# A change to a kernel

A Trainium2 kernel in raw Bass. Each change is traced through the code before it is run; then its result is given, and at the end why.

## The inputs

From the reference program:

~~~python
D_MODEL = 1024
BATCH = 1
SEQ = 512
DEPTH = 1
CTX_LEN = 256
GRID_W = 64
N_SUBLAYERS = 3
D_FF = 2816
FFN_HALF = 0.5
GLA_HEADS = 4
GLA_DK = 64
GLA_DV = 128
GLA_GATE_RANK = 16
GLA_GATE_NORMALIZER = 16.0
HGRN_HEADS = 4
HGRN_DK = 128
HGRN_DV = 128
GLA_QK = GLA_HEADS * GLA_DK
GLA_V = GLA_HEADS * GLA_DV
HGRN_K = HGRN_HEADS * HGRN_DK
HGRN_V = HGRN_HEADS * HGRN_DV
MIX_WIDTH = GLA_V + HGRN_V
IN_SPLITS = (GLA_QK, GLA_QK, GLA_V, GLA_V, GLA_GATE_RANK, GLA_GATE_RANK, HGRN_K, HGRN_K, HGRN_K, HGRN_V, HGRN_V)
IN_WIDTH = sum(IN_SPLITS)
CHUNK = 32
LN_EPS = 1e-5
NORM_EPS = 1e-6
POS_THETA = 10000.0
DN_ALPHA = (2.0 * DEPTH) ** 0.25
DN_BETA = (8.0 * DEPTH) ** -0.25
kernel_name = "hybrid_gla_hgrn2_dit_layer"
_drawn_inputs = setup_inputs
def setup_inputs(seed: int = 0) -> dict:
    key = jax.random.key(seed)
    ks = jax.random.split(key, 24)
    f32 = jnp.float32
    def w(k, shape, fan_in, scale=1.0):
        return jax.random.normal(k, shape, f32) * (scale * fan_in ** -0.5)
    def noise(k, shape, scale):
        return jax.random.normal(k, shape, f32) * scale
    n_mod = 3 * N_SUBLAYERS
    return {
        "x": jax.random.normal(ks[0], (BATCH, SEQ, D_MODEL), f32),
        "c": jax.random.normal(ks[1], (BATCH, D_MODEL), f32),
        "ctx": jax.random.normal(ks[2], (BATCH, CTX_LEN, D_MODEL), f32),
        "c_ctx": jax.random.normal(ks[3], (D_MODEL,), f32),
        "w_ada": w(ks[4], (DEPTH, D_MODEL, n_mod * D_MODEL), D_MODEL, 0.5),
        "b_ada": noise(ks[5], (DEPTH, n_mod * D_MODEL), 0.02),
        "ln_gain": 1.0 + noise(ks[6], (DEPTH, N_SUBLAYERS, D_MODEL), 0.05),
        "ln_bias": noise(ks[7], (DEPTH, N_SUBLAYERS, D_MODEL), 0.02),
        "ffn1_w_in": w(ks[8], (DEPTH, D_MODEL, 2 * D_FF), D_MODEL),
        "ffn1_w_out": w(ks[9], (DEPTH, D_FF, D_MODEL), D_FF, DN_BETA),
        "w_mix_in": w(ks[10], (DEPTH, D_MODEL, IN_WIDTH), D_MODEL),
        "gla_a2_fwd": w(ks[11], (DEPTH, GLA_GATE_RANK, GLA_QK), GLA_GATE_RANK),
        "gla_a2_bwd": w(ks[12], (DEPTH, GLA_GATE_RANK, GLA_QK), GLA_GATE_RANK),
        "gla_a_bias_fwd": noise(ks[13], (DEPTH, GLA_QK), 0.1),
        "gla_a_bias_bwd": noise(ks[14], (DEPTH, GLA_QK), 0.1),
        "hgrn_lb_logits": noise(ks[15], (2, DEPTH + 1, HGRN_K), 0.1),
        "gla_norm_gain": 1.0 + noise(ks[16], (DEPTH, GLA_DV), 0.05),
        "hgrn_norm_gain": 1.0 + noise(ks[17], (DEPTH, HGRN_DV), 0.05),
        "w_mix_out": w(ks[18], (DEPTH, MIX_WIDTH, D_MODEL), MIX_WIDTH, DN_BETA),
        "ffn2_w_in": w(ks[19], (DEPTH, D_MODEL, 2 * D_FF), D_MODEL),
        "ffn2_w_out": w(ks[20], (DEPTH, D_FF, D_MODEL), D_FF, DN_BETA),
    }
def setup_inputs(seed=0):
    import zlib
    import numpy as np
    out = dict(_drawn_inputs(seed))
    spreads = {}
    factors = {'ctx': 7.275,
     'c_ctx': 8.0,
     'b_ada': 5.222,
     'gla_a2_fwd': 3.587,
     'gla_a_bias_fwd': 8.0,
     'gla_a_bias_bwd': 8.0,
     'hgrn_lb_logits': 8.0,
     'gla_norm_gain': 8.0,
     'hgrn_norm_gain': 8.0}
    for name, (base, spread) in spreads.items():
        noise = np.random.default_rng([zlib.crc32(name.encode()), seed]).standard_normal(out[name].shape)
        drawn = base * np.exp(spread * noise) if base else spread * noise
        out[name] = jnp.asarray(drawn.astype(out[name].dtype))
    for name, factor in factors.items():
        out[name] = (out[name] * factor).astype(out[name].dtype)
    return out
~~~

## The kernel

This version passes the check below. Parts that the changes do not touch are left out, as marked.

~~~python
from contextlib import ExitStack
import concourse.bass as bass
from concourse import mybir
F32 = mybir.dt.float32
F32R = mybir.dt.float32r
I32 = mybir.dt.int32
ALU = mybir.AluOpType
ACT = mybir.ActivationFunctionType
P = 128
D = 1024
KT = D // P
FF = 2816
CTX, SEQ = 256, 512
TOK = CTX + SEQ
TT = TOK // 128
TC, TL = CTX // P, SEQ // P
CHUNK = 32
CPT = P // CHUNK
HALF = 64
NH = SEQ // HALF
W = 512
ALPHA = 2.0 ** 0.25
C_GQ, C_GK, C_GV, C_GG, C_LR = 0, 256, 512, 1024, 1536
C_RQ, C_RFF, C_RFB, C_RI, C_RG = 1568, 2080, 2592, 3104, 3616
R_BADA, R_GBIAS, R_LB, R_GAIN, R_C = 0, 72, 76, 92, 94
N_ROWS = 110
SLOT = 8 * 256
ADA_FIRST, ADA_BLOCKS = 8, 36
# ... lines 29 to 56 left out
JOB = {key: i for i, key in enumerate(JOBS)}
# ... lines 58 to 64 left out
def counted(keys):
    return {key: i for i, key in enumerate(keys)}
def out_keys(tag):
    tiles = TC if tag == "C" else TL
    return [(tag, part, half, i) for part in range(len(FFN_PARTS[tag])) for half in range(2) for i in range(tiles)]
Y = counted(out_keys("L1") + out_keys("C") + [("M", p, half, 2 * p + i) for p in range(2) for half in range(2)
                                              for i in range(2)] + out_keys("L2"))
# ... lines 72 to 78 stand in the diff
STAT = counted([("pre", "lat", 0, i) for i in range(TL)] + [("pre", "ctx", 0, i) for i in range(TC)]
               + [("post", "lat", 0, i) for i in range(TL)] + [("pre", "lat", 1, i) for i in range(TL)]
               + [(what, "ctx", 1 if what == "pre" else 0, i) for i in range(TC) for what in ("post", "pre")]
               + [(what, "lat", 2 if what == "pre" else 1, i) for i in range(TL) for what in ("post", "pre")]
# ... lines 83 to 101 left out
def build(nc, t, out):
    with ExitStack() as ctx:
        def sb(name, shape, dt=F32, where=ctx):
            return where.enter_context(nc.sbuf_tensor(name, shape, dt))
        def sem(name):
            return ctx.enter_context(nc.semaphore(name))
        h_hi = sb("h_hi", [P, KT, TOK], F32R)
        h_lo = sb("h_lo", [P, KT, TOK], F32R)
        xl = sb("xl", [P, TL, D])
        ident = sb("ident", [P, P])
        ones = sb("ones", [P, P])
        cols = sb("cols", [P, N_ROWS])
        mods = sb("mods", [P, 72, 2])
        scale1 = sb("scale1", [P, KT, 2])
# ... lines 116 to 118 left out
        c_cols = sb("c_cols", [P, KT, CHUNK])
        quad_sum = sb("quad_sum", [P, 2])
        stats = sb("stats", [P, 12])
        mv = sb("mv", [P, TL + TC, 2])
        std = sb("std", [P, TL + TC])
        rstd = sb("rstd", [P, TL + TC])
        eps_ln = sb("eps_ln", [P, 1])
        eps_rms = sb("eps_rms", [P, 1])
        smask = sb("smask", [P, SEQ], mybir.dt.bfloat16)
# ... lines 128 to 134 left out
        with ExitStack() as s0:
# ... lines 136 to 140 left out
            gate_b = sb("gate_b", [P, D], F32, s0)
            xn = sb("xn", [P, D], F32, s0)
            hfull0 = sb("hfull", [P, KT, P], F32, s0)
            xc = sb("xc", [P, TC, D], F32, s0)
            glu = sb("glu", [P, 2, W], F32, s0)
            ada_block = sb("ada_block", [P, KT, 256], F32, s0)
            ada_row = sb("ada_row", [P, 256], F32, s0)
# ... lines 148 to 163 stand in the diff
                for s in range(2):
                    dst.append(sb(f"half_{kind}{s}", [P, SLOT // 2], dt, s2))
                    beside.append(sb(f"beside_{kind}{s}", [P, SLOT // 2], F32, s2))
            X0, L, K, EX = (b[:, 0:TOK] for b in beside[0:4])
            CS = [b[:, TOK:TOK + CTX] for b in beside[0:2]]
# ... lines 169 to 184 left out
            SQ = sb("squares", [P, SEQ], F32, s2)
        TAIL, TAILU, KINV, QDEC, QST = zip(set0, set1)
        TAILX = [TAIL[d][:, CTX:TOK] for d in range(2)]
# ... lines 188 to 200 stand in the diff
        def tokens_of(tag):
            return (SEQ, CTX) if tag == "C" else (0, SEQ)
        def hidden_of(tag):
            return {"L1": hid_lat, "C": hid_ctx, "L2": hid_last}[tag]
        def h_cols(q):
            what, _, i = list(PRE)[q]
            c0 = (0 if what == "lat" else SEQ) + i * P
            return slice(c0, c0 + P)
# ... lines 209 to 240 left out
        s_quad = sem("quadrant_sum_ready")
        s_const = sem("constants_loaded")
# ... lines 243 to 249 stand in the diff
        s_done = [sem(f"slot{s}_products_done") for s in range(2)]
        s_ada_first = [sem(f"ada_slot{i}_loaded") for i in range(4)]
        s_ada_loaded = sem("ada_loaded")
        s_ada_done = sem("ada_products_done")
        s_ada_out = sem("ada_evacuated")
        s_ada_row = sem("ada_rows_taken")
        s_ada_turned = sem("ada_rows_turned")
        s_cols_ps = sem("cols_turned")
        s_cols = sem("cols_ready")
# ... lines 259 to 261 left out
        s_scale = sem("scale_ready")
        s_stat = sem("stats_ready")
        s_std = sem("std_ready")
        s_xn = sem("xn_ready")
# ... lines 266 to 275 stand in the diff
        s_gate = sem("gate_rows_ready")
        s_xnew = sem("x_updated")
# ... lines 278 to 359 left out
        def _(sp):
            def load(i):
# ... lines 362 to 367 left out
                if key[1:2] == ("in",):
                    tag, _, part, j = key
                    c0 = (sum(FFN_PARTS[tag][:part]) + j) * P
                    src = w2i if tag == "L2" else w1i
                    dst = raw.rearrange("p (k u c) -> p k u c", u=2, c=P)
                    for u in range(2):
                        sp.dma_start(dst[:, :, u, :], src[:, :, u * FF + c0:u * FF + c0 + P]).then_inc(s_loaded[s], 16)
                    return
                if key[1:2] == ("out",):
# ... lines 377 to 379 left out
                    src, c0, width = (w2o if tag == "L2" else w1o), half * W, W
                elif key[0] == "V":
                    src, k0, kk, c0, width = wmi, 4 * key[2], 4, (C_GV, C_RI)[key[1]], W
                elif key[0] == "LR":
                    src, k0, kk, c0, width = wmi, 0, KT, C_LR, 32
                elif key[0] == "mix":
                    src, k0, kk, c0, width = wmi, 0, KT, mix_column(key[1], key[2]), P
                elif key[0] == "early":
                    src, k0, kk, c0, width = wmo, 2 * key[2], 2, key[1] * W, W
                else:
                    src, k0, kk, c0, width = wmo, 4 * key[3], 4, key[2] * W, W
                dst = raw.rearrange("p (k c) -> p k c", c=width)
                mid = (kk + 1) // 2
                for a, b in ((0, mid), (mid, kk)):
                    sp.dma_start(dst[:, a:b, :], src[:, k0 + a:k0 + b, c0:c0 + width]).then_inc(s_loaded[s], 16)
            def gain_bias(s):
                for dst, name in ((gain_b, "ln_gain"), (bias_b, "ln_bias")):
# ... lines 397 to 431 stand in the diff
                if key == ("L2", "in", 0, 6):
                    sp.wait_ge(s_xnew, POST["lat", 1, TL - 1] + 1)
                    gain_bias(2)
            for i in range(TL):
                sp.wait_ge(s_xnew, POST["lat", 2, i] + 1)
                sp.dma_start(out[i * P:(i + 1) * P, :], xl[:, i, :]).then_inc(s_out, 16)
            sp.wait_ge(s_out, 16 * TL)
# ... lines 439 to 454 stand in the diff
                ada(m)
            nc.gpsimd.memset(eps_ln[:, :], 1e-5).then_inc(s_zero, 1)
            nc.gpsimd.memset(eps_rms[:, :], 1e-6).then_inc(s_zero, 1)
            for d in range(2):
                nc.gpsimd.memset(fq[d][:, :], 1.0).then_inc(s_zero, 1)
# ... lines 460 to 471 stand in the diff
            pool.wait_ge(s_smask, 16)
            nc.gpsimd.memset(smask[:, CHUNK::HALF], 1.0).then_inc(s_zero, 1)
            for m in range(ADA_FIRST, ADA_BLOCKS):
                ada(m)
            pool.wait_ge(s_h, PRE["ctx", 1, TC - 1] + 1)
# ... lines 477 to 483 left out
            def plus_one(g, name):
# ... lines 485 to 487 left out
                nc.gpsimd.tensor_scalar(buf, buf, BIG, 1.0, ALU.min, ALU.add).then_inc(s_sc, 1)
# ... lines 489 to 513 left out
        def _(act):
            def wait_done(i):
                act.wait_ge(s_done[i % 2], i // 2 + 1)
            def split_hi(i):
                if i >= len(JOBS):
                    return
                s, n = i % 2, i // 2
                raw, hi, _ = weights(i)
                act.wait_ge(s_loaded[s], 32 * n + 32)
                if n:
                    act.wait_ge(s_done[s], n)
                if JOBS[i][:2] == ("mo", 0):
                    act.wait_ge(s_tailu, n2(len(GROUPS) - 1, 1))
                nc.scalar.activation(hi, raw, ACT.Copy).then_inc(s_hi[s], 1)
            def std_of(what, stream, s, a, b):
                act.wait_ge(s_stat, STAT[what, stream, s, b - 1] + 1)
                c = stat_col(stream, 0)
                nc.scalar.activation(std[:, c + a:c + b], mv[:, c + a:c + b, 1], ACT.Sqrt, bias=eps_ln[:, :]
                                     ).then_inc(s_std, 1)
            def modulate(q):
                what, s, i = list(PRE)[q]
# ... lines 535 to 541 stand in the diff
                                               scale=scale1[:, k, v:v + 1])
                ins.then_inc(s_mod, 1)
            def high_part(q):
                act.wait_ge(s_mod, q + 1)
                nc.scalar.activation(h_hi[:, :, h_cols(q)], hfull0[:, :, :], ACT.Copy).then_inc(s_hhi, 1)
            def gate_rows(n, tiles_before):
# ... lines 548 to 550 left out
                nc.scalar.activation(gate_b[:, :].rearrange("p (a b) -> p a b", b=W), ps[:, b:b + 2, :], ACT.Copy,
                                     scale=1.0 if n == 2 else 0.5).then_inc(s_gate, 1)
            def ffn(tag):
# ... lines 554 to 556 left out
                for part, tiles in enumerate(FFN_PARTS[tag]):
                    for j in range(tiles):
# ... lines 559 to 562 left out
                        nc.scalar.activation(glu[:, j % 2, 0:n], ps[:, 2 * (j % 2), 0:n], ACT.Silu).then_inc(s_silu, 1)
# ... lines 564 to 572 left out
            def between(tag, b):
# ... lines 574 to 581 left out
                if tag == "C":
# ... lines 583 to 586 left out
                    if b in (15, 17, 19, 21):
                        modulate(PRE["lat", 1, (b - 15) // 2])
                    if b in (16, 18, 20, 22):
                        high_part(PRE["lat", 1, (b - 16) // 2])
                    if b == 24:
# ... lines 592 to 597 stand in the diff
                                 cols[:, R_C:R_C + 16].rearrange("p (v k) -> p v k", v=2), ACT.Silu
                                 ).then_inc(s_silu_c, 1)
# ... lines 600 to 633 stand in the diff
                std_of("post", "ctx", 0, i, i + 1)
                std_of("pre", "ctx", 1, i, i + 1)
                modulate(PRE["ctx", 1, i])
                high_part(PRE["ctx", 1, i])
            nc.scalar.preload_act_table_set("natural_log_exp_and_others")
            def v_tile(v, tile):
# ... lines 640 to 644 left out
                nc.scalar.activation(vtok[:, tile, v * W:(v + 1) * W], ps[:, bank, :], ACT.Copy).then_inc(s_vev, 1)
# ... lines 646 to 654 left out
            nc.scalar.activation(lr[:, 0:CTX], ps[0:32, 1, 0:CTX], ACT.Copy).then_inc(s_lr, 1)
# ... lines 656 to 673 left out
            def gla_abs(g, d):
                act.wait_ge(s_z, Z[g, d] + 1)
                act.wait_ge(s_ld, n2(g, d) - 1)
                bias = cols[:, R_GBIAS + 2 * d + g:R_GBIAS + 2 * d + g + 1]
# ... lines 678 to 852 left out
        def _(dve):
            own = [0]
            def link(ins):
                own[0] += 1
                ins.then_inc(s_own, 1)
                dve.wait_ge(s_own, own[0])
            def wait_done(i):
                dve.wait_ge(s_done[i % 2], i // 2 + 1)
            def split_lo(i):
                if i >= len(JOBS):
                    return
                s, n = i % 2, i // 2
                raw, hi, lo = weights(i)
                dve.wait_ge(s_hi[s], n + 1)
                if JOBS[i][:2] == ("mo", 0):
# ... lines 868 to 877 stand in the diff
            def statistics(what, stream, s, i):
                x, c = x_of(stream, i), stat_col(stream, i)
                for h in range(2):
                    ins = nc.vector.bn_stats(stats[:, 6 * h:6 * h + 6], x[:, h * W:(h + 1) * W])
                link(ins)
                nc.vector.bn_aggr(mv[:, c, :], stats[:, :]).then_inc(s_stat, 1)
                dve.wait_ge(s_stat, STAT[what, stream, s, i] + 1)
            def reciprocal_std(what, stream, s, i):
                c = stat_col(stream, i)
                dve.wait_ge(s_std, STD[what, stream, s, i])
                link(nc.vector.reciprocal(rstd[:, c:c + 1], std[:, c:c + 1]))
# ... lines 889 to 899 stand in the diff
                c, x = stat_col(stream, i), x_of(stream, i)
                dve.wait_ge(s_gb, 32 * (s + 1))
                link(nc.vector.scalar_tensor_tensor(out=x, in0=x, scalar=mv[:, c, 0:1], in1=gain_b[:, :],
                                                    op0=ALU.subtract, op1=ALU.mult))
            def post_scale(stream, s, i):
                c, x = stat_col(stream, i), x_of(stream, i)
                reciprocal_std("post", stream, s, i)
                nc.vector.scalar_tensor_tensor(out=x, in0=x, scalar=rstd[:, c:c + 1], in1=bias_b[:, :],
                                               op0=ALU.mult, op1=ALU.add).then_inc(s_xnew, 1)
                dve.wait_ge(s_xnew, POST[stream, s, i] + 1)
            def add_output(key, gate):
# ... lines 911 to 919 left out
                if part == 0 or tag == "M":
                    ins = nc.vector.scalar_tensor_tensor(out=x, in0=x, scalar=ALPHA, in1=bank, op0=ALU.mult, op1=ALU.add)
                else:
# ... lines 923 to 929 stand in the diff
            def ffn(tag, gate):
                c0, n = tokens_of(tag)
# ... lines 932 to 934 left out
                for part, tiles in enumerate(FFN_PARTS[tag]):
                    for j in range(tiles):
# ... lines 937 to 943 left out
                        nc.vector.tensor_tensor(hf, ps[:, 2 * (j % 2) + 1, 0:n], hf, ALU.mult).then_inc(s_hf, 1)
# ... lines 945 to 965 left out
            def between(tag, b):
                if tag == "L1":
                    if b == 3:
                        dve.wait_ge(s_ctx, 32)
# ... lines 970 to 978 left out
                if tag == "C":
                    if 1 <= b <= 4:
                        if b == 1:
                            dve.wait_ge(s_yev, Y["L1", 1, 1, TL - 1] + 1)
# ... lines 983 to 989 left out
                        scale_of(1)
                    if b in (16, 18, 20, 22):
# ... lines 992 to 1010 stand in the diff
            link(ins)
            nc.vector.tensor_copy(amask[:, :, :], tri[:, :, :]).then_inc(s_tri, 1)
            dve.wait_ge(s_lbe, 1)
            link(nc.vector.tensor_tensor(lb1[:, :, :], ex[:, :, 0, :], ex[:, :, 1, :], ALU.add))
# ... lines 1015 to 1051 stand in the diff
                dve.wait_ge(s_yev, Y["C", 0, 1, TC - 1] + 1)
                statistics("post", "ctx", 0, i)
                post_center("ctx", 0, i)
# ... lines 1055 to 1064 left out
            def forget_plus_one(g, d):
                dve.wait_ge(s_e, FG[g, d] + 1)
                nc.vector.tensor_scalar(X0, X0, BIG, 1.0, ALU.min, ALU.add).then_inc(s_e1, 1)
            def forget(g, d):
                n = GROUPS[g][1]
                dve.wait_ge(s_sig, FG[g, d] + 1)
                nc.vector.tensor_scalar(X0, X0, lb1[:, d, n:n + 1], lb[:, d, n:n + 1], ALU.mult, ALU.add).then_inc(s_f, 1)
# ... lines 1072 to 1074 left out
            def gla_min(g, d):
                dve.wait_ge(s_abs, Z[g, d] + 1)
                dve.wait_ge(s_tail, n2(g, d) - 1)
                bias = cols[:, R_GBIAS + 2 * d + g:R_GBIAS + 2 * d + g + 1]
# ... lines 1079 to 1085 left out
            def scans(g, d):
# ... lines 1087 to 1095 left out
                src, dst = (L[:, 1:CTX][:, ::-1], CS[0][:, 0:CTX - 1][:, ::-1]) if d == 0 else (L[:, 0:CTX - 1], CS[1][:, 1:CTX])
# ... lines 1097 to 1142 left out
            def states(g, d):
# ... lines 1144 to 1146 left out
                for step in range(TL):
# ... lines 1148 to 1150 left out
                    else:
                        tile = order(d)[step - 1]
                        ins = nc.vector.scalar_tensor_tensor(out=St[:, step, :], in0=St[:, step - 1, :],
# ... lines 1154 to 1318 left out
        def _(pe):
# ... lines 1320 to 1323 left out
            def ready(i):
                pe.wait_ge(s_lo[i % 2], i // 2 + 1)
            def project(i, width, c, m, cells, k0=0, k1=KT):
                hi, lo = (x.rearrange("p (k c) -> p k c", c=width) for x in weights(i)[1:])
                for bank, a, n, off in cells:
                    for k in range(k0, k1):
                        ins = product(ps[0:m, bank, off:off + n], hi[:, k, c:c + m], lo[:, k, c:c + m],
# ... lines 1331 to 1355 stand in the diff
                                              xn[:, k * P:(k + 1) * P], ident[:, :])
# ... lines 1357 to 1363 stand in the diff
                    ins = nc.tensor.matmul(ps[:, b + k // 4, (k % 4) * P:(k % 4 + 1) * P], column, ident[:, :],
                                           start=True, stop=True)
# ... lines 1366 to 1376 left out
            def hidden(tag, part, j, a, n, last=True):
                i = JOB[tag, "in", part, j]
                c0 = tokens_of(tag)[0]
                ready(i)
                hidden_free(tag, part, j)
                for u in range(2):
                    ins = project(i, 256, u * P, P, [(2 * (j % 2) + u, c0 + a, n, a)])
                    if u == 0 and ada_of(i) is not None:
                        ada(ada_of(i))
                if ada_of(i) is not None:
                    ada_turn(ada_of(i))
                if last:
                    ins.then_inc(s_done[i % 2], 1)
# ... lines 1390 to 1409 left out
                                    if tag == "L1" and part == 0 and tile == 0:
# ... lines 1411 to 1441 left out
            def between(tag, b):
                if tag == "L1":
                    if b in (5, 6):
                        turn(PRE["ctx", 0, b - 5])
                    if b == 8:
                        pe.wait_ge(s_mod, PRE["ctx", 0, TC - 1] + 1)
                        gate_rows(0, 12)
                if tag == "C":
                    if b in (15, 17, 19, 21):
                        turn(PRE["lat", 1, (b - 15) // 2])
                    if b == 24:
                        pe.wait_ge(s_mod, PRE["lat", 1, TL - 1] + 1)
                        gate_rows(1, 12)
# ... lines 1455 to 1478 stand in the diff
            for v in range(2):
                a_b = [JOB["V", v, ab] for ab in range(2)]
                for tiles in (range(TC, TT), range(TC)):
                    for ab, i in enumerate(a_b):
                        hi, lo = (x.rearrange("p (k c) -> p k c", c=W) for x in weights(i)[1:])
                        ready(i)
                        for tile in tiles:
                            bank = tile - TC if tile >= TC else TL + tile
                            if ab == 0:
                                if tile >= TC:
                                    pe.wait_ge(s_h, PRE["lat", 1, TL - 1] + 1)
                                else:
                                    pe.wait_ge(s_h, PRE["ctx", 1, tile] + 1)
# ... lines 1492 to 1504 left out
                                turn(PRE["ctx", 1, 0 if tile == TC else 1])
# ... lines 1506 to 1762 left out
    prow, pcol = position_rows()
# ... lines 1764 to 1768 left out
        "k_smask": np.tile(starts[None, :], (P, 1)).astype(mybir.dt.np(mybir.dt.bfloat16)),
# ... lines 1770 to 1793 left out
~~~

## The check

Each version is built for the chip and then run in the instruction-level simulator with its race detector on. The run must end, and the outputs must be finite and agree with the reference within bounds. A version can fail by a data race, a semaphore race, a deadlock, NaN or inf, wrong values, a read of memory that it has not written, or a refusal by the build. The simulator fills memory that was never written with NaN and refuses most reads of bytes that still belong to an earlier tile.

## Change 1, to the kernel above

~~~diff
--- before.py
+++ after.py
@@ -72,7 +72,7 @@
 LAST_TILE = {"L1": TL - 1, "C": TC - 1, "L2": TL - 1}
 YS = counted([key for key in Y if key[3] != (2 * key[1] + 1 if key[0] == "M" else LAST_TILE[key[0]])])
 HID = counted([(tag, part, j) for tag in ("L1", "C", "L2") for part, n in enumerate(FFN_PARTS[tag]) for j in range(n)])
-PRE = counted([("lat", 0, i) for i in range(TL)] + [("ctx", 0, i) for i in range(TC)] + [("lat", 1, i) for i in range(TL)]
+PRE = counted([("ctx", 0, i) for i in range(TC)] + [("lat", 1, i) for i in range(TL)]
               + [("ctx", 1, i) for i in range(TC)] + [("lat", 2, i) for i in range(TL)])
 POST = counted([("lat", 0, i) for i in range(TL)] + [("ctx", 0, i) for i in range(TC)]
                + [("lat", s, i) for s in (1, 2) for i in range(TL)])
@@ -148,16 +148,19 @@
             with ExitStack() as s1:
                 ada_slots = [ada_block] + [sb(f"ada_block{i}", [P, KT, 256], F32, s1) for i in range(1, 4)]
                 rows = sb("rows", [P, P], F32, s1)
-                prow = [sb(f"prow{i}", [P, W], F32, s1) for i in range(TL)]
+                prow = sb("prow", [8, W], F32, s1)
                 pcol = sb("pcol", [P, W], F32, s1)
                 tri = sb("tri", [P, 2, P], F32, s1)
+                xnT = sb("xnT", [P, KT, SEQ], F32, s1)
             with ExitStack() as s1:
                 hid_lat = [sb(f"hid_{x}_lat", [P, 11, W], F32R, s1) for x in ("hi", "lo")]
             with ExitStack() as s1:
                 hid_ctx = [sb(f"hid_{x}_ctx", [P, 22, CTX], F32R, s1) for x in ("hi", "lo")]
             with ExitStack() as s1:
                 hid_last = [sb(f"hid_{x}_last", [P, 11, W], F32R, s1) for x in ("hi", "lo")]
-        hfull1 = glu[:, :, :].rearrange("p a (b c) -> p (a b) c", c=P)
+        mod_k = hfull0[:, :, :].rearrange("p (a b) c -> p a (b c)", a=2)
+        first_row = glu[:, 0, :]
+        spread = gate_b[0:8, 0:SEQ]
         with ExitStack() as s2:
             v_raw, v_hi, v_lo, beside = [], [], [], []
             for kind, (dst, dt) in (("raw", (v_raw, F32)), ("hi", (v_hi, F32R)), ("lo", (v_lo, F32R))):
@@ -188,13 +191,14 @@
         ps = ctx.enter_context(nc.psum_tensor("ps", [P, 8, W], F32))
         ada_row_ps = ps[:, 7, 0:256]
         ada_ps = ps[:, 7, 256:260].rearrange("p (a b) -> p a b", b=2)
+        first_row_ps = [ps[:, 7, i * 256:(i + 1) * 256] for i in range(2)]
+        first_ada_ps = ps[:, 4, 0:8].rearrange("p (u a b) -> p u a b", u=2, b=2)
+        cols_ps = ps[:, 4, 256:256 + N_ROWS]
         def x_of(what, i):
             return xl[:, i, :] if what == "lat" else xc[:, i, :]
         def stat_col(what, i):
             return i if what == "lat" else TL + i
         def turn_banks(q):
-            if q == 1:
-                return 4, 3
             return (5, 6) if q < PRE["ctx", 1, 0] else (6, 7)
         def ada_slot(m):
             return ada_slots[m % 4 if m < ADA_FIRST else 0]
@@ -243,7 +247,20 @@
         s_x = [sem(f"x{i}_loaded") for i in range(TL)]
         s_smask = sem("scan_mask_loaded")
         s_ctx = sem("context_loaded")
-        s_pos = sem("positions_added")
+        s_pos = sem("position_columns_added")
+        s_prow = sem("position_rows_loaded")
+        s_pcol = sem("position_columns_loaded")
+        s_ones = sem("ones_loaded")
+        s_spread = sem("row_spreader_ready")
+        s_posps = sem("position_rows_spread")
+        s_fxn = sem("first_tokens_normalized")
+        s_fturned = sem("first_tokens_turned")
+        s_xnT = sem("first_turned_tokens_taken")
+        s_fada = sem("first_ada_products_done")
+        s_frow = sem("first_ada_rows_taken")
+        s_fpair = sem("first_ada_pair_turned")
+        s_fout = sem("first_ada_pair_evacuated")
+        s_hk = sem("first_h_tile_ready")
         s_loaded = [sem(f"slot{s}_loaded") for s in range(2)]
         s_hi = [sem(f"slot{s}_hi_ready") for s in range(2)]
         s_lo = [sem(f"slot{s}_lo_ready") for s in range(2)]
@@ -266,10 +283,9 @@
         s_turned = sem("x_turned")
         s_mod = sem("modulated")
         s_hhi = sem("h_hi_ready")
-        s_fmod = sem("h_first_tiles_modulated")
+        s_fmod = sem("first_h_tile_modulated")
         s_lbd = sem("lb_differences_ready")
-        s_fhi = sem("h_first_tiles_hi_ready")
-        s_first = sem("h_first_half_ready")
+        s_fhi = sem("first_h_tile_hi_ready")
         s_h = sem("h_ready")
         s_gb = sem("gain_bias_loaded")
         s_gate_ps = sem("gate_rows_made")
@@ -397,35 +413,25 @@
                     sp.dma_start(dst[:, :], t[name][s:s + 1, :].broadcast_to([P, D])).then_inc(s_gb, 16)
             def tokens(i):
                 sp.dma_start(xl[:, i, :], t["x"][i * P:(i + 1) * P, :]).then_inc(s_x[i], 16)
-                for r in range(2):
-                    sp.dma_start(prow[i][r * 64:(r + 1) * 64, :],
-                                 t["k_prow"][2 * i + r:2 * i + r + 1, :].broadcast_to([64, W])).then_inc(s_x[i], 16)
-            sp.dma_start(rows[R_C:R_C + 8, :], t["c"]).then_inc(s_const, 16)
-            sp.dma_start(rows[R_C + 8:R_C + 16, :], t["c_ctx"]).then_inc(s_const, 16)
-            sp.dma_start(rows[R_BADA:R_BADA + 72, :], t["b_ada"]).then_inc(s_const, 16)
-            sp.dma_start(rows[R_GBIAS:R_GBIAS + 2, :], t["gla_a_bias_fwd"]).then_inc(s_const, 16)
-            sp.dma_start(rows[R_GBIAS + 2:R_GBIAS + 4, :], t["gla_a_bias_bwd"]).then_inc(s_const, 16)
-            sp.dma_start(rows[R_LB:R_LB + 16, :], t["hgrn_lb_logits"]).then_inc(s_const, 16)
-            sp.dma_start(rows[R_GAIN:R_GAIN + 1, :], t["gla_norm_gain"]).then_inc(s_const, 16)
-            sp.dma_start(rows[R_GAIN + 1:R_GAIN + 2, :], t["hgrn_norm_gain"]).then_inc(s_const, 16)
-            sp.dma_start(ident[:, :], t["k_ident"]).then_inc(s_const, 16)
-            sp.dma_start(ones[:, :], t["k_ones"]).then_inc(s_const, 16)
-            sp.dma_start(pcol[:, :], t["k_pcol"]).then_inc(s_x[0], 16)
             tokens(0)
-            tokens(1)
+            sp.dma_start(pcol[:, :], t["k_pcol"]).then_inc(s_pcol, 16)
+            for i in range(1, TL):
+                tokens(i)
             load(0)
             load(1)
-            for i in range(2, TL):
-                tokens(i)
-            for i in range(TC):
-                sp.dma_start(xc[:, i, :], t["ctx"][i * P:(i + 1) * P, :]).then_inc(s_ctx, 16)
-            sp.dma_start(smask[:, :], t["k_smask"][:, 0:SEQ]).then_inc(s_smask, 16)
-            gain_bias(0)
+            sp.dma_start(ones[:, :], t["k_ones"]).then_inc(s_ones, 16)
+            for m in range(4):
+                sp.wait_ge(s_ada_first[m], 32)
             for i in range(2, len(JOBS)):
                 key = JOBS[i]
                 if key[0] == "mo" and key[1] == 0:
                     sp.wait_ge(s_ex, n2(len(GROUPS) - 1, 1))
                 load(i)
+                if i == 3:
+                    for j in range(TC):
+                        sp.dma_start(xc[:, j, :], t["ctx"][j * P:(j + 1) * P, :]).then_inc(s_ctx, 16)
+                    sp.dma_start(smask[:, :], t["k_smask"][:, 0:SEQ]).then_inc(s_smask, 16)
+                    gain_bias(0)
                 if key == ("mo", 0, 1, 1):
                     sp.wait_ge(s_o, ATT[len(GROUPS) - 1, 0, KT - 1] + 1)
                     gain_bias(1)
@@ -439,16 +445,16 @@
         @block.gpsimd
         def _(pool):
             def ada(m):
-                if m >= ADA_FIRST:
-                    pool.wait_ge(s_ada_done, m)
+                if m > ADA_FIRST:
+                    pool.wait_ge(s_ada_done, m - ADA_FIRST)
                 elif m >= 4:
-                    pool.wait_ge(s_ada_done, m - 3)
+                    pool.wait_ge(s_fada, m - 3 if m < ADA_FIRST else ADA_FIRST)
                 b = ADA_SEQ[m]
                 pool.dma_start(ada_slot(m)[:, :, :], wad[:, :, b * 256:(b + 1) * 256]
                                ).then_inc(s_ada_first[m % 4] if m < ADA_FIRST else s_ada_loaded, 16)
             def positions(i):
-                pool.wait_ge(s_x[i], 64 if i == 0 else 48)
-                nc.gpsimd.tensor_tensor(xl[:, i, 0:W], xl[:, i, 0:W], prow[i][:, :], ALU.add)
+                pool.wait_ge(s_x[i], 16)
+                pool.wait_ge(s_pcol, 16)
                 nc.gpsimd.tensor_tensor(xl[:, i, W:D], xl[:, i, W:D], pcol[:, :], ALU.add).then_inc(s_pos, 1)
             nc.gpsimd.memset(c_cols[:, :, :], 0.0).then_inc(s_czero, 1)
             for m in range(4):
@@ -460,12 +466,10 @@
                 nc.gpsimd.memset(fu[d][:, :], 1.0).then_inc(s_zero, 1)
                 nc.gpsimd.memset(dn[d][:, :], 0.0).then_inc(s_zero, 1)
                 nc.gpsimd.memset(a2[d][:, :], 0.0).then_inc(s_a2z, 1)
-            positions(0)
-            positions(1)
+            for i in range(TL):
+                positions(i)
             for m in range(4, ADA_FIRST):
                 ada(m)
-            for i in range(2, TL):
-                positions(i)
             pool.wait_ge(s_a2z, 2)
             pool.dma_start(a2[0][0:16, :], t["gla_a2_fwd"]).then_inc(s_a2, 16)
             pool.dma_start(a2[1][16:32, :], t["gla_a2_bwd"]).then_inc(s_a2, 16)
@@ -535,7 +539,10 @@
                 v = 1 if what == "ctx" else 0
                 act.wait_ge(s_scale, 4 + s)
                 act.wait_ge(s_turned, q + 1)
-                act.wait_ge(s_h, q)
+                if q:
+                    act.wait_ge(s_h, q)
+                else:
+                    act.wait_ge(s_hk, KT)
                 for k in range(KT):
                     ins = nc.scalar.activation(hfull0[:, k, :], ps[:, turn_banks(q)[k // 4], (k % 4) * P:(k % 4 + 1) * P],
                                                ACT.Identity, bias=mods[:, (3 * s + 1) * KT + k, v:v + 1],
@@ -592,6 +599,12 @@
                         gate_rows(1, Y["L1", 1, 1, TL - 1] + 1)
                 if tag == "L2" and b == 8:
                     gate_rows(3, Y["M", 1, 1, 3] + 1)
+            act.dma_start(ident[:, :], t["k_ident"]).then_inc(s_const, 16)
+            for row, n, name in ((R_C, 8, "c"), (R_C + 8, 8, "c_ctx"), (R_BADA, 72, "b_ada"), (R_GBIAS, 2, "gla_a_bias_fwd"),
+                                 (R_GBIAS + 2, 2, "gla_a_bias_bwd"), (R_LB, 16, "hgrn_lb_logits"),
+                                 (R_GAIN, 1, "gla_norm_gain"), (R_GAIN + 1, 1, "hgrn_norm_gain")):
+                act.dma_start(rows[row:row + n, :], t[name]).then_inc(s_const, 16)
+            act.dma_start(prow[:, :], t["k_prow"]).then_inc(s_prow, 16)
             act.wait_ge(s_cols, 1)
             act.wait_ge(s_czero, 1)
             nc.scalar.activation(c_cols[:, :, 0:2].rearrange("p k v -> p v k"),
@@ -600,34 +613,29 @@
             act.wait_ge(s_lbd, 1)
             nc.scalar.activation(small[:, 16:32], small[:, 16:32], ACT.Exp).then_inc(s_lbe, 1)
             act.wait_ge(s_zero, 8)
-            std_of("pre", "lat", 0, 0, 1)
-            std_of("pre", "lat", 0, 1, 2)
-            split_hi(0)
-            split_hi(1)
-            std_of("pre", "lat", 0, 2, 3)
-            std_of("pre", "lat", 0, 3, 4)
-            act.wait_ge(s_turned, 2)
+            def take_turned(i):
+                act.wait_ge(s_fturned, i + 1)
+                nc.scalar.activation(xnT[:, :, i * P:(i + 1) * P], ps[:, 5:7, :].rearrange("p a (b c) -> p (a b) c", c=P),
+                                     ACT.Copy).then_inc(s_xnT, 1)
+            for i in range(TL):
+                std_of("pre", "lat", 0, i, i + 1)
+                if i >= 2:
+                    take_turned(i - 2)
+            take_turned(TL - 2)
+            take_turned(TL - 1)
+            act.wait_ge(s_xnT, TL)
             for pair in range(4):
-                act.wait_ge(s_ada_out, 2 * pair + 2)
                 act.wait_ge(s_scale, pair + 1)
-                for q, dst in enumerate((hfull0, hfull1)):
-                    for k in (2 * pair, 2 * pair + 1):
-                        ins = nc.scalar.activation(dst[:, k, :],
-                                                   ps[:, turn_banks(q)[k // 4], (k % 4) * P:(k % 4 + 1) * P],
-                                                   ACT.Identity, bias=mods[:, KT + k, 0:1], scale=scale1[:, k, 0:1])
-                    ins.then_inc(s_mod if pair == 3 else s_fmod, 1)
-                if pair % 2:
-                    a = 4 * (pair // 2)
-                    for q, src in enumerate((hfull0, hfull1)):
-                        if pair == 1:
-                            act.wait_ge(s_fmod, 3 + q)
-                        else:
-                            act.wait_ge(s_mod, q + 1)
-                        nc.scalar.activation(h_hi[:, a:a + 4, h_cols(q)], src[:, a:a + 4, :], ACT.Copy
-                                             ).then_inc(s_fhi, 1)
-            for q in (2, 3):
-                modulate(q)
-                high_part(q)
+                for k in (2 * pair, 2 * pair + 1):
+                    if k >= 2:
+                        act.wait_ge(s_hk, k - 1)
+                    nc.scalar.activation(mod_k[:, k % 2, :], xnT[:, k, :], ACT.Identity, bias=mods[:, KT + k, 0:1],
+                                         scale=scale1[:, k, 0:1]).then_inc(s_fmod, 1)
+                for k in (2 * pair, 2 * pair + 1):
+                    act.wait_ge(s_fmod, k + 1)
+                    nc.scalar.activation(h_hi[:, k, 0:SEQ], mod_k[:, k % 2, :], ACT.Copy).then_inc(s_fhi, 1)
+                if pair < 2:
+                    split_hi(pair)
             ffn("L1")
             ffn("C")
             for i in range(TC):
@@ -868,10 +876,10 @@
                     dve.wait_ge(s_tailu, n2(len(GROUPS) - 1, 1))
                 nc.vector.tensor_tensor(lo, raw, hi.bitcast(F32), ALU.subtract).then_inc(s_lo[s], 1)
             def ada_take(m):
-                dve.wait_ge(s_ada_done, m + 1)
+                dve.wait_ge(s_ada_done, m + 1 - ADA_FIRST)
                 nc.vector.tensor_copy(ada_row[:, :], ada_row_ps).then_inc(s_ada_row, 1)
             def ada_out(m):
-                dve.wait_ge(s_ada_turned, m + 1)
+                dve.wait_ge(s_ada_turned, m + 1 - ADA_FIRST)
                 b = ADA_SEQ[m]
                 bias = cols[:, 2 * b:2 * b + 2].unsqueeze(2).to_broadcast([P, 2, 2])
                 nc.vector.tensor_tensor(mods[:, 2 * b:2 * b + 2, :], ada_ps, bias, ALU.add).then_inc(s_ada_out, 1)
@@ -889,11 +897,14 @@
             def normalize(stream, s, i):
                 q, c, x = PRE[stream, s, i], stat_col(stream, i), x_of(stream, i)
                 reciprocal_std("pre", stream, s, i)
-                dve.wait_ge(s_turned, q)
+                if q:
+                    dve.wait_ge(s_turned, q)
+                else:
+                    dve.wait_ge(s_fturned, TL)
                 nc.vector.tensor_scalar(xn[:, :], x, mv[:, c, 0:1], rstd[:, c:c + 1], ALU.subtract, ALU.mult
                                         ).then_inc(s_xn, 1)
             def low_part(q):
-                dve.wait_ge(s_hhi, q - 1)
+                dve.wait_ge(s_hhi, q + 1)
                 nc.vector.tensor_tensor(h_lo[:, :, h_cols(q)], hfull0[:, :, :], h_hi[:, :, h_cols(q)].bitcast(F32),
                                         ALU.subtract).then_inc(s_h, 1)
             def post_center(stream, s, i):
@@ -923,7 +934,7 @@
                     ins = nc.vector.tensor_tensor(x, x, bank, ALU.add)
                 ins.then_inc(s_yev, 1)
             def scale_of(s):
-                dve.wait_ge(s_ada_out, (8, 20, 32)[s])
+                dve.wait_ge(s_ada_out, (0, 12, 24)[s])
                 dve.wait_ge(s_mod, (0, PRE["ctx", 0, TC - 1] + 1, PRE["ctx", 1, TC - 1] + 1)[s])
                 nc.vector.tensor_scalar(scale1[:, :, :], mods[:, 24 * s:24 * s + 8, :], 1.0, None,
                                         ALU.add).then_inc(s_scale, 1)
@@ -992,19 +1003,64 @@
                         low_part(PRE["lat", 1, (b - 16) // 2])
                     if b in (14, 16, 18, 20):
                         normalize("lat", 1, (b - 14) // 2)
-            dve.wait_ge(s_const, 16 * 10)
+            dve.wait_ge(s_const, 16 * 9)
+            nc.vector.tensor_copy(spread.rearrange("p (a b) -> p a b", b=64),
+                                  ident[0:8, 0:8].unsqueeze(2).to_broadcast([8, 8, 64])).then_inc(s_spread, 1)
             link(nc.vector.tensor_tensor(quad_sum[:, :], ident[:, 0:2], ident[:, CHUNK:CHUNK + 2], ALU.add))
             link(nc.vector.tensor_tensor(quad_sum[:, :], quad_sum[:, :], ident[:, 2 * CHUNK:2 * CHUNK + 2], ALU.add))
             nc.vector.tensor_tensor(quad_sum[:, :], quad_sum[:, :], ident[:, 3 * CHUNK:3 * CHUNK + 2],
                                     ALU.add).then_inc(s_quad, 1)
             dve.wait_ge(s_cols_ps, 1)
-            nc.vector.tensor_copy(cols[:, :], ps[:, 0, 0:N_ROWS]).then_inc(s_cols, 1)
+            nc.vector.tensor_copy(cols[:, :], cols_ps).then_inc(s_cols, 1)
             dve.wait_ge(s_cols, 1)
             lg = cols[:, R_LB:R_LB + 16].rearrange("p (d l h) -> p d l h", d=2, l=2)
             ex = small[:, 16:32].rearrange("p (d l h) -> p d l h", d=2, l=2)
             link(nc.vector.tensor_tensor(lb[:, :, :], lg[:, :, 0, :], lg[:, :, 1, :], ALU.max))
             nc.vector.tensor_tensor(ex[:, :, 0, :], lg[:, :, 0, :], lb[:, :, :], ALU.subtract)
             nc.vector.tensor_tensor(ex[:, :, 1, :], lg[:, :, 1, :], lb[:, :, :], ALU.subtract).then_inc(s_lbd, 1)
+            def first_statistics(i):
+                dve.wait_ge(s_x[i], 16)
+                dve.wait_ge(s_posps, i + 1)
+                link(nc.vector.tensor_tensor(xl[:, i, 0:W], ps[:, i, :], xl[:, i, 0:W], ALU.add))
+                dve.wait_ge(s_pos, i + 1)
+                statistics("pre", "lat", 0, i)
+            def first_normalize(i):
+                reciprocal_std("pre", "lat", 0, i)
+                if i:
+                    dve.wait_ge(s_fturned, i)
+                nc.vector.tensor_scalar(xn[:, :], xl[:, i, :], mv[:, i, 0:1], rstd[:, i:i + 1], ALU.subtract, ALU.mult
+                                        ).then_inc(s_fxn, 1)
+            def first_modulation(pair):
+                for m in (2 * pair, 2 * pair + 1):
+                    dve.wait_ge(s_fada, m + 1)
+                    if pair:
+                        dve.wait_ge(s_fpair, pair)
+                    nc.vector.tensor_copy(first_row[:, (m % 2) * 256:(m % 2 + 1) * 256], first_row_ps[m % 2]
+                                          ).then_inc(s_frow, 1)
+                dve.wait_ge(s_fpair, pair + 1)
+                dst = mods[:, 0:16, :].rearrange("p (u b j) v -> p u b j v", u=2, b=4)[:, :, pair, :, :]
+                bias = cols[:, 0:16].rearrange("p (u b j) -> p u b j", u=2, b=4)[:, :, pair, :]
+                nc.vector.tensor_tensor(dst, first_ada_ps, bias.unsqueeze(3).to_broadcast([P, 2, 2, 2]), ALU.add
+                                        ).then_inc(s_fout, 1)
+                dve.wait_ge(s_fout, pair + 1)
+                nc.vector.tensor_scalar(scale1[:, 2 * pair:2 * pair + 2, :], mods[:, 2 * pair:2 * pair + 2, :], 1.0, None,
+                                        ALU.add).then_inc(s_scale, 1)
+            def first_low(k):
+                dve.wait_ge(s_fhi, k + 1)
+                nc.vector.tensor_tensor(h_lo[:, k, 0:SEQ], mod_k[:, k % 2, :], h_hi[:, k, 0:SEQ].bitcast(F32), ALU.subtract
+                                        ).then_inc(s_hk, 1)
+            first_statistics(0)
+            for i in range(1, TL):
+                first_statistics(i)
+                first_normalize(i - 1)
+            first_normalize(TL - 1)
+            for pair in range(4):
+                first_modulation(pair)
+                first_low(2 * pair)
+                first_low(2 * pair + 1)
+                if pair < 2:
+                    split_lo(pair)
+            dve.wait_ge(s_ones, 16)
             for d in range(2):
                 src, dst = (ident[:, :], tri[:, d, :]) if d == 0 else (ident[:, ::-1], tri[:, d, ::-1])
                 ins = nc.vector.tensor_tensor_scan(dst, ones[:, :], src, 0.0, ALU.mult, ALU.add)
@@ -1015,37 +1071,6 @@
             link(nc.vector.reciprocal(lb1[:, :, :], lb1[:, :, :]))
             link(nc.vector.tensor_tensor(lb[:, :, :], ex[:, :, 0, :], lb1[:, :, :], ALU.mult))
             link(nc.vector.tensor_scalar(lb1[:, :, :], lb[:, :, :], -1.0, 1.0, ALU.mult, ALU.add))
-            def first_scale(pair):
-                dve.wait_ge(s_ada_out, 2 * pair + 1)
-                nc.vector.tensor_scalar(scale1[:, 2 * pair:2 * pair + 2, :], mods[:, 2 * pair:2 * pair + 2, :], 1.0, None,
-                                        ALU.add).then_inc(s_scale, 1)
-            dve.wait_ge(s_pos, 1)
-            statistics("pre", "lat", 0, 0)
-            normalize("lat", 0, 0)
-            for pair in range(4):
-                ada_take(2 * pair)
-                ada_out(2 * pair)
-                first_scale(pair)
-                if pair < 3:
-                    dve.wait_ge(s_pos, pair + 2)
-                    statistics("pre", "lat", 0, pair + 1)
-                if pair == 1:
-                    normalize("lat", 0, 1)
-                if pair == 2:
-                    split_lo(0)
-                    split_lo(1)
-                    normalize("lat", 0, 2)
-                ada_take(2 * pair + 1)
-                ada_out(2 * pair + 1)
-            for a in (0, 4):
-                for q, src in enumerate((hfull0, hfull1)):
-                    dve.wait_ge(s_fhi, 2 * (a // 4) + q + 1)
-                    nc.vector.tensor_tensor(h_lo[:, a:a + 4, h_cols(q)], src[:, a:a + 4, :],
-                                            h_hi[:, a:a + 4, h_cols(q)].bitcast(F32), ALU.subtract
-                                            ).then_inc(s_h if a else s_first, 1)
-            normalize("lat", 0, 3)
-            low_part(2)
-            low_part(3)
             ffn("L1", ("lat", 0))
             ffn("C", ("ctx", 0))
             for i in range(TC):
@@ -1331,25 +1356,25 @@
                                       h_hi[:, k, a:a + n], h_lo[:, k, a:a + n], k == 0, k == KT - 1)
                 return ins
             def ada(m):
-                if m < ADA_FIRST:
-                    pe.wait_ge(s_ada_first[m % 4], 16 * (m // 4 + 1))
-                else:
-                    pe.wait_ge(s_ada_loaded, 16 * (m - ADA_FIRST + 1))
-                pe.wait_ge(s_ada_out, m)
+                pe.wait_ge(s_ada_loaded, 16 * (m - ADA_FIRST + 1))
+                if m > ADA_FIRST:
+                    pe.wait_ge(s_ada_out, m - ADA_FIRST)
+                else:
+                    pe.wait_ge(s_frow, ADA_FIRST)
                 for k in range(KT):
                     q0 = (k % CPT) * CHUNK
                     ins = nc.tensor.matmul(ada_row_ps[q0:q0 + CHUNK, :], c_cols[:, k, :], ada_slot(m)[:, k, :],
                                            start=k < CPT, stop=k >= KT - CPT)
                 ins.then_inc(s_ada_done, 1)
             def ada_turn(m):
-                pe.wait_ge(s_ada_row, m + 1)
+                pe.wait_ge(s_ada_row, m + 1 - ADA_FIRST)
                 for j in range(2):
                     ins = nc.tensor.matmul(ada_ps[:, j, :], ada_row[:, j * P:(j + 1) * P], quad_sum[:, :],
                                            start=True, stop=True)
                 ins.then_inc(s_ada_turned, 1)
             def turn(q):
                 pe.wait_ge(s_xn, q + 1)
-                if q > 1:
+                if q:
                     pe.wait_ge(s_mod, q)
                 for k in range(KT):
                     ins = nc.tensor.transpose(ps[:, turn_banks(q)[k // 4], (k % 4) * P:(k % 4 + 1) * P],
@@ -1357,7 +1382,7 @@
                 ins.then_inc(s_turned, 1)
             def gate_rows(n, blocks):
                 s, v = ((0, 0), (0, 1), (1, 0), (2, 0))[n]
-                pe.wait_ge(s_ada_out, blocks)
+                pe.wait_ge(s_ada_out, blocks - ADA_FIRST)
                 b = (5, 5, 4, 6)[n]
                 for k in range(KT):
                     column = mods[:, (3 * s + 2) * KT + k, v:v + 1].to_broadcast([P, P])
@@ -1455,24 +1480,61 @@
                 if tag == "L2" and b == 8:
                     pe.wait_ge(s_mod, PRE["lat", 2, TL - 1] + 1)
                     gate_rows(3, 36)
-            pe.wait_ge(s_const, 16 * 10)
-            nc.tensor.transpose(ps[:, 0, 0:N_ROWS], rows[0:N_ROWS, :], ident[0:N_ROWS, 0:N_ROWS]).then_inc(s_cols_ps, 1)
+            def first_ada(m):
+                pe.wait_ge(s_ada_first[m % 4], 16 * (m // 4 + 1))
+                if m >= 2:
+                    pe.wait_ge(s_frow, m - 1)
+                for k in range(KT):
+                    q0 = (k % CPT) * CHUNK
+                    ins = nc.tensor.matmul(first_row_ps[m % 2][q0:q0 + CHUNK, :], c_cols[:, k, :], ada_slot(m)[:, k, :],
+                                           start=k < CPT, stop=k >= KT - CPT)
+                ins.then_inc(s_fada, 1)
+            def first_pair_turn(pair):
+                pe.wait_ge(s_frow, 2 * pair + 2)
+                if pair:
+                    pe.wait_ge(s_fout, pair)
+                for u in range(2):
+                    for j in range(2):
+                        c = 256 * u + j * P
+                        ins = nc.tensor.matmul(first_ada_ps[:, u, j, :], first_row[:, c:c + P], quad_sum[:, :],
+                                               start=True, stop=True)
+                ins.then_inc(s_fpair, 1)
+            def first_turn(i):
+                pe.wait_ge(s_fxn, i + 1)
+                if i:
+                    pe.wait_ge(s_xnT, i)
+                for k in range(KT):
+                    ins = nc.tensor.transpose(ps[:, 5 + k // 4, (k % 4) * P:(k % 4 + 1) * P], xn[:, k * P:(k + 1) * P],
+                                              ident[:, :])
+                ins.then_inc(s_fturned, 1)
+            def first_products(pair):
+                pe.wait_ge(s_hk, 2 * pair + 2)
+                for j in range(2):
+                    i = JOB["L1", "in", 0, j]
+                    ready(i)
+                    for u in range(2):
+                        ins = project(i, 256, u * P, P, [(2 * j + u, 0, SEQ, 0)], 2 * pair, 2 * pair + 2)
+                    if pair == 3:
+                        ins.then_inc(s_done[i % 2], 1)
+            pe.wait_ge(s_const, 16 * 9)
+            nc.tensor.transpose(cols_ps, rows[0:N_ROWS, :], ident[0:N_ROWS, 0:N_ROWS]).then_inc(s_cols_ps, 1)
+            pe.wait_ge(s_prow, 16)
+            pe.wait_ge(s_spread, 1)
+            for i in range(TL):
+                nc.tensor.matmul(ps[:, i, :], spread[:, i * P:(i + 1) * P], prow[:, :], start=True, stop=True).then_inc(s_posps, 1)
             pe.wait_ge(s_silu_c, 1)
             pe.wait_ge(s_quad, 1)
-            for m in range(ADA_FIRST):
-                ada(m)
-                ada_turn(m)
-                if m in (1, 3):
-                    turn(m // 2)
-            pe.wait_ge(s_first, 2)
-            pe.wait_ge(s_h, 2)
-            hidden("L1", 0, 0, 0, 256, False)
-            turn(2)
-            hidden("L1", 0, 1, 0, 256, False)
-            turn(3)
-            pe.wait_ge(s_h, TL)
-            hidden("L1", 0, 0, 256, 256)
-            hidden("L1", 0, 1, 256, 256)
+            for i in range(TL):
+                first_turn(i)
+                if i < 2:
+                    first_ada(i)
+            first_pair_turn(0)
+            for pair in range(1, 4):
+                first_ada(2 * pair)
+                first_ada(2 * pair + 1)
+                first_pair_turn(pair)
+                first_products(pair - 1)
+            first_products(3)
             ffn("L1")
             pe.wait_ge(s_h, PRE["ctx", 0, TC - 1] + 1)
             ffn("C")
~~~

### Trace

1. The hunks, in order.
- `PRE` loses ("lat",0,·): q 0,1 = ctx 0; 2..5 = lat 1; 6,7 = ctx 1; 8..11 = lat 2.
- SBUF: `prow` becomes [8,512]; new `xnT` [128,8,512]; views `mod_k` (hfull0), `first_row` (glu[:,0]), `spread` (gate_b[0:8]).
- PSUM: `first_row_ps` in bank 7; `first_ada_ps` and `cols_ps` in bank 4; `turn_banks` loses q==1.
- New semaphores s_prow to s_hk; s_first removed.
- SP: constants leave; ctx, smask and gain_bias(0) move behind load(3); new waits on s_ada_first.
- Pool: ada waits rebased; positions adds only `pcol`.
- ACT: modulate waits s_hk for q=0; constant DMAs; new first phase.
- DVE: ada, normalize, low_part, scale_of rebased; `first_*` functions.
- PE: ada, turn, gate_rows rebased; `first_*` functions; banks 0–3 take position rows.

2. Constants. ACT issues ident plus 8 row DMAs on s_const: 144, and DVE and PE both wait `16 * 9`, the full count. Rows 94+16 = 110 = N_ROWS are covered. `ones` has s_ones, waited before the scans. gate_rows reads only mods and ident.

3. Space. prow drops from 4×2 KiB to 2 KiB, xnT adds 16 KiB, and the first s1 block is about 24+0.5+2+2+1+16 = 45.5 KiB. hid_lat in the sibling block takes 2×22 = 44 KiB. The excess is about 1.5 KiB; the total cannot be formed from the printed lines.

4. Position rows. DVE writes `spread` after s_const. PE waits s_prow 16 and s_spread 1, then writes banks 0–3 with one s_posps increment each. With K=8, token t of tile i picks row 2i + t//64, as the old broadcast did. `first_statistics(i)` waits s_x[i] and `s_posps, i + 1`, then reads bank i (one PSUM input). Pool writes columns W:D after s_x[i] and s_pcol; `s_pos, i + 1` precedes statistics. first_products rewrites banks 0–3 only after s_hk≥2, which follows all four linked adds on DVE.

5. Turn chain. first_normalize(i) rewrites xn after `s_fturned, i`. first_turn(i) waits s_fxn i+1 and s_xnT i, so banks 5 and 6 alternate between PE and ACT. Is there a cycle, given that ACT runs std 0,1,2, take(0), std 3, take(1..3)? DVE runs stat0, stat1, norm0, stat2, norm1, stat3, norm2, norm3. take(0) needs turn0, which needs norm0 and std0. norm2 needs turn1, which needs take(0) and norm1. norm3 needs std3 and turn2, which needs take(1). Every wait resolves.

6. Bank 7. `first_row_ps[0]` is columns 0:256 and `first_row_ps[1]` is columns 256:512 of one bank. Each first_ada writes quadrants `q0 = (k % 4) * 32`, so all four. The written-bits hold: first_ada(0) completes its group before first_ada(1) starts, and a start clears bits, not data.

7. Does DVE read bank 7 while PE writes it? Pair 0: PE order is turn0, ada0, turn1, ada1, turn2, turn3. DVE's first copy follows norm3, which waits s_fturned≥3 from turn2, issued after ada1. The Trainium skill, "PSUM — Partial Sum Buffer", states that matmuls start and complete in program order, so ada1 is finished and pair 0 closes.

Pair 1: PE issues `first_ada(2)` then `first_ada(3)`. The latter waits only s_ada_first[3]≥16 and `s_frow, m - 1` = 2. DVE's copy for m=2 waits `s_fada, m + 1` = 3 and `s_fpair, pair` = 1. Neither includes ada3, which gives s_fada=4, and ada3 does not wait for s_frow≥3. So DVE reads ps[:,7,0:256] with no order against PE writing ps[:,7,256:512]. ACT gives no indirect order: DVE's preceding first_low(0,1) and split_lo(0) hang on s_scale 1 and s_hi, which trace back to first_pair_turn(0), before ada2. The same page states that two engines on one bank and quadrant collide even at disjoint columns. The pattern recurs at m=4/5 (ada5 waits s_frow 4, copy 4 waits s_fada 5) and at m=6/7. The opposite half closes: ada(2·pair) follows first_pair_turn(pair−1), which waited for both copies. The finding is an unordered PE write and DVE read of bank 7, first at ada3 against copy 2.

8. Bank 4. The cols copy precedes s_frow on DVE, and s_silu_c depends on s_cols, so first_pair_turn(0) is after it. The read of first_ada_ps waits `s_fpair, pair + 1`; the next turn waits `s_fout, pair`. first_row is rewritten after `s_fpair, pair`. The mods view matches the old use only if ADA_SEQ alternates blocks pair and 4+pair, which the old first_scale and the old ACT loop together imply; ADA_SEQ is left out.

9. Modulation. ACT waits s_xnT 4 and s_scale pair+1, which follows s_fout. mod_k[k%2] is rewritten after `s_hk, k - 1`, the low part of k−2. first_low(k) waits s_fhi k+1. first_products(pair) waits s_hk 2·pair+2 and ready(0), ready(1). split_lo(1) runs in DVE pair 1, which needs only s_fpair 2, issued before first_products(0), so no cycle arises. Groups start at k==0 and stop at k==7 in banks 0–3; s_done gets 1 per slot as before.

10. Ada slots. Pool ada(4..7) waits s_fada 1..4, ada(8) waits 8, and ada(9) waits s_ada_done 1. Each reload follows the matmuls that read the slot. PE ada(8) waits s_frow 8, which orders bank 7 after all copies. The rebased counts agree: 20−8 = 12, 32−8 = 24, blocks−8. SP waits `s_ada_first[m], 32`, the final total, reached without anything that SP issues after this wait. hid_lat overlays xnT, rows, prow and tri; its first writes follow s_done, after s_hk 8, and tri is read earlier on DVE. The writers are left out.

11. Rebased counters. modulate(0) waits s_hk 8 before overwriting hfull0. s_hhi now counts from q=0, so `q + 1` fits. normalize q=0 waits s_fturned 4. turn(0) into banks 5 and 6 follows take(3) through s_xnT, s_fmod and s_hk. `scale_of(0)` waits 0 and 0 and rewrites scale1; ACT's last read is ordered through first_low(7), and its placement is left out. s_scale: four first increments, then scale_of gives 5; modulate waits 4+s, and whether scale_of(0) is called is not printed. The later ctx load only delays s_ctx, s_smask and s_gb, all waited at full counts.

12. Weighing. The build risks (space, 8-partition operands) are small and unproven. The bank 7 conflict in step 7 lacks any ordering on every schedule, and occurs early, at pair 1. It would be missed only if the detector compared bytes and not banks, since the columns are disjoint. The forecast is a data race in PSUM bank 7.

Verdict before the run: it fails with a data race (chance of passing: 27 in 100).

### Result

The version failed with a data race.

~~~text
PsumBankConflict: PSUM bank conflict (core 0): DVE READ(ps) and the earlier PE WRITE(ps) both use PSUM bank 7, partitions 0-31, and nothing orders them: the earlier instruction is PE instruction #70 and engine DVE is only synchronized with PE instructions through #65.
Prior Instruction I-4375 :  PE Matmult out=[dt.float32@ps_set+3840:[[4096, 32], [1, 256]]] in=[dt.float32@ada_block3_set+1024:[[2048, 128], [1, 256]], dt.float32@c_cols_set+128:[[256, 128], [1, 32]]] start_tensor_calc=False stop_tensor_calc=True tile_size=(128, 32) tile_position=(0, 0) 
Current Instruction I-2296 : DVE TensorCopy wait:S[first_ada_pair_turned]>=1 out=[dt.float32@glu_set:[[1024, 128], [1, 256]]] in=[dt.float32@ps_set+3584:[[4096, 128], [1, 256]]]  update:S[first_ada_rows_taken]++1
~~~

## Trying a fix

Step 7 found this fault. `ada_block3` at ps 3840 is `first_ada(3)` (k = 4, bank 7, column 256); the TensorCopy from ps 3584 is copy 2. `pe.wait_ge(s_frow, m - 1)` must count copy m-1 too, which mends m = 5 and 7 alike.

~~~diff
--- before.py
+++ after.py
@@ -1484,5 +1484,5 @@
                 pe.wait_ge(s_ada_first[m % 4], 16 * (m // 4 + 1))
                 if m >= 2:
-                    pe.wait_ge(s_frow, m - 1)
+                    pe.wait_ge(s_frow, m)
                 for k in range(KT):
                     q0 = (k % CPT) * CHUNK
~~~

From m = 2 on, each ada waits for the copy of the row before it, so bank 7 alternates strictly. Nothing that copy m-1 needs (ada m-1, the earlier turns on PE, SP's loads, and work on ACT, DVE and Pool) waits for ada m, so no cycle arises. Rows 0 and 1 keep no such wait: copy 0 follows turn 2, so waiting there would deadlock. The SBUF total and left-out writers over `xnT` remain the risk, though this build reached simulation. Chance of passing: 80 in 100.

The patched version passed the check.

The run confirms the one wait closes the fault for rows 3, 5 and 7; it was not run on a chip. It cures, as one bank needs this order. It gives up the overlap of odd products with the even row's copy: `first_ada(3)` now also stands behind `first_low(0)`, `first_low(1)` and `split_lo(0)`, which precede copy 2 on DVE. Putting `first_row_ps[1]` in another bank, with its own ordering, is another place to mend.

## Why change 1 failed

The deciding rule, one engine at a time per bank and quadrant, comes from the message and from the Trainium skill, "PSUM — Partial Sum Buffer". That page states that such a collision on trn2 raises an error even at disjoint columns and mostly gives colliding readers wrong data, so a chip is harmed when the two overlap. In the earlier kernel, `pe.wait_ge(s_ada_out, m)` held each bank 7 product behind the previous evacuation.

The trace in hindsight. Step 7 decided it, and it named the pair that the message reports.

The result settles that for two engines on one PSUM quadrant the detector compares banks and not bytes, the doubt that step 12 left open. The failing version had already been built and simulated, which settles the doubts about space and the 8-partition operands for the build. Step 8 rested on the unprinted `ADA_SEQ`, step 10 on the unprinted `hid_lat` writers, and step 11 on left-out lines that would show whether and where `scale_of(0)` is called; the patched version leaves all three as they were and passes the check. The repeats at m=4/5 and m=6/7 follow from the code but no run reported them; the patched version orders them with the same line.

To carry over. When a change double-buffers a matmul output in PSUM, check that the two buffers lie in different banks (or quadrants). If they are column halves of one bank, the read of one half and the TensorE write of the other need a semaphore between them.
